# A change to a kernel

A Trainium2 kernel in Tile for eight cores. Each change is traced through the code before it is run; then its result is given, and at the end why.

## The inputs

From the reference program:

~~~python
D_MODEL = 2048
BATCH = 1
SEQ = 512
DEPTH = 1
CONV_WIDTH = D_MODEL // 2
ATTN_WIDTH = D_MODEL - CONV_WIDTH
DIFF_HEAD_DIM = 64
V_HEAD_DIM = 2 * DIFF_HEAD_DIM
N_DIFF_HEADS = ATTN_WIDTH // V_HEAD_DIM
CONV_KERNEL = 31
D_FF = -(-8 * D_MODEL // (3 * 256)) * 256
IN_WIDTH = 2 * CONV_WIDTH + 3 * ATTN_WIDTH
Q_BLOCK = 128
EPS = 1e-6
LN_EPS = 1e-5
kernel_name = "hymba_conformer_conv_diff_attn_swiglu"
_first_inputs = setup_float32
_narrow_inputs = setup_float32
~~~

The reference program's inputs, by name, type and shape, before any split over the cores:

~~~text
x: bfloat16 [1, 512, 2048]
norm1_g: bfloat16 [1, 2048]
w_in: bfloat16 [1, 2048, 5120]
conv_w: bfloat16 [1, 31, 1024]
conv_b: bfloat16 [1, 1024]
conv_ln_g: bfloat16 [1, 1024]
conv_ln_b: bfloat16 [1, 1024]
lam_q1: bfloat16 [1, 64]
lam_k1: bfloat16 [1, 64]
lam_q2: bfloat16 [1, 64]
lam_k2: bfloat16 [1, 64]
subln_g: bfloat16 [1, 128]
w_out: bfloat16 [1, 2048, 2048]
norm2_g: bfloat16 [1, 2048]
w_gate: bfloat16 [1, 2048, 5632]
w_up: bfloat16 [1, 2048, 5632]
w_down: bfloat16 [1, 5632, 2048]
final_g: bfloat16 [2048]
~~~

## The kernel

This version passes the check below. Parts that the changes do not touch are left out, as marked.

~~~python
import numpy as np
import ml_dtypes
import concourse.bass as bass
import concourse.tile as tile
from concourse import mybir
BF = mybir.dt.bfloat16
F32 = mybir.dt.float32
AF = mybir.ActivationFunctionType
OP = mybir.AluOpType
AX = mybir.AxisListType
MESH = ("core_a", "core_b", "hbm")
GROUPS = [list(range(8))]
EPS = 1e-6
LN_EPS = 1e-5
def input_shard_spec():
    return {
        "conv_w": (None, None, MESH),
        "conv_b": (None, MESH),
        "conv_ln_g": (None, MESH),
        "conv_ln_b": (None, MESH),
        "norm2_g": (None, MESH),
        "w_out": (None, None, MESH),
# ... lines 23 to 30 left out
    sel = np.zeros((128, 8, 128), np.float32)
# ... lines 32 to 38 left out
    grp = (p[:, None] // 8 == p[None, :] // 8).astype(np.float32) / 2048
# ... lines 40 to 45 left out
def kernel(tc, ins, outs):
    nc = tc.nc
    V, A, PE, PO, SP = nc.vector, nc.scalar, nc.tensor, nc.gpsimd, nc.sync
# ... lines 49 to 53 left out
    with (
# ... lines 55 to 62 left out
        tc.psum_pool(name="acc", bufs=4) as pacc,
        tc.psum_pool(name="tp", bufs=2) as ptp,
        tc.psum_pool(name="sc", bufs=2) as psc,
    ):
        pid = SP.partition_id()
        pidv = V.partition_id()
        w_in = o2.tile([128, 16, 5, 128], BF, name="w_in", offset=0)
        w_out = wp.tile([128, 16, 256], BF, name="w_out")
        w_g = wp.tile([128, 16, 2, 704], BF, name="w_g")
        w_m = wp.tile([128, 16, 2, 64], BF, name="w_m")
        xt = o1.tile([128, 2, 2048], BF, name="xt", offset=0)
        xown = wp.tile([128, 4, 256], BF, name="xown")
        small = wp.tile([128, 3, 128], BF, name="small")
        selb = wp.tile([8, 4, 128], BF, name="selb")
        sel = wp.tile([128, 8, 128], BF, name="sel")
        grp = wp.tile([128, 128], F32, name="grp")
        vecs = wp.tile([6, 128], BF, name="vecs")
        vecw = wp.tile([31, 128], BF, name="vecw")
        vec1 = wp.tile([16, 128], BF, name="vec1")
        lamv = wp.tile([1, 4, 64], BF, name="lamv")
        fg8 = wp.tile([8, 256], BF, name="fg8")
        ident, maskt, rep = small[:, 0, :], small[:, 1, :], small[:, 2, :]
        x = ins["x"]
        win_v = ins["w_in"][0, :, :].rearrange("(t p) (j c) -> p t j c", p=128, j=5)
        A.dma_start(out=small[:, 0, :], in_=d_small[:, 0:128])
        A.dma_start(out=vec1[:], in_=ins["norm1_g"][:, :].flatten().rearrange("(a b) -> a b", b=128))
        A.dma_start(out=xt[:, 1, :], in_=x[0, 128:256, :])
        A.dma_start(out=vecw[:], in_=ins["conv_w"][0, :, :])
        for t in range(1):
            for c in range(2):
                SP.dma_start(out=xt[:, t, 1024 * c:1024 * c + 1024], in_=x[0, t * 128:(t + 1) * 128, 1024 * c:1024 * c + 1024])
        row = 0
        for nm, n, eng in (("norm2_g", 2, PO), ("conv_b", 1, PO), ("conv_ln_g", 1, PO), ("conv_ln_b", 1, PO), ("subln_g", 1, PO)):
            eng.dma_start(out=vecs[row:row + n, :], in_=ins[nm][:, :].flatten().rearrange("(a b) -> a b", b=128))
            row += n
        PO.dma_start(out=selb[:].rearrange("p a b -> p (a b)"), in_=d_small[0:8, 384:896])
        PO.dma_start(out=small[:, 1:3, :].rearrange("p a b -> p (a b)"), in_=d_small[:, 128:384])
        for i, nm in enumerate(("lam_q1", "lam_k1", "lam_q2", "lam_k2")):
            PO.dma_start(out=lamv[:, i, :], in_=ins[nm][:, :])
        def load_in(js, n):
            for k in range(0, 16, n):
                for j in range(js.start, js.stop):
                    SP.dma_start(out=w_in[:, k:k + n, j, :], in_=win_v[:, k:k + n, j, bass.ds(pid * 128, 128)])
        xown_v = x[0, :, :].rearrange("(t p) c -> p t c", p=128)
        SP.dma_start(out=xown[:, 2:4, :], in_=xown_v[:, 2:4, bass.ds(pid * 256, 256)])
        load_in(slice(0, 2), 4)
        load_in(slice(2, 4), 4)
        load_in(slice(4, 5), 4)
        def load_late():
            PO.memset(w_out[0:1, 0, 0:2], 0.0)
            SP.dma_start(out=w_out[:], in_=ins["w_out"][0, :, :].rearrange("(t p) c -> p t c", p=128))
            SP.dma_start(out=xown[:, 0:2, :], in_=xown_v[:, 0:2, bass.ds(pid * 256, 256)])
            load_gu(0, [0])
            load_gu(1, [0], 0, 2)
        def load_misc():
            PO.memset(sel[0:1, 0, 0:2], 0.0)
            PO.memset(grp[0:1, 0:2], 0.0)
            SP.dma_start(out=fg8[:], in_=ins["final_g"][:].rearrange("(a b) -> a b", b=256))
            SP.dma_start(out=sel[:].rearrange("p a b -> p (a b)"), in_=d_sel[:, :])
            SP.dma_start(out=grp[:], in_=d_grp[:, :])
        def load_wd(a):
            if a == 0:
                PO.memset(w_d[0:1, 0:3, 0:2], 0.0)
                SP.dma_start(out=w_d[:, 0:3, :], in_=ins["w_down"][0, 0:384, :].rearrange("(t p) c -> p t c", p=128))
                return
            PO.memset(w_d[0:1, 3:5, 0:2], 0.0)
            PO.memset(w_d5[0:1, 0, 0:2], 0.0)
            PO.memset(w_d5[64:65, 0, 0:2], 0.0)
            SP.dma_start(out=w_d[:, 3:5, :], in_=ins["w_down"][0, 384:640, :].rearrange("(t p) c -> p t c", p=128))
            wd5 = ins["w_down"][0, 640:704, :].rearrange("p (a b c) -> b p a c", a=2, b=2)
            for b in range(2):
                SP.dma_start(out=w_d5[64 * b:64 * b + 64, :, :], in_=wd5[b])
        def load_gu(q, js, lo=0, hi=4):
            for j in js:
                k0, k1 = 4 * q + lo, 4 * q + hi
                PO.memset(w_g[0:1, k0, j, 0:2], 0.0)
                SP.dma_start(out=w_g[:, k0:k1, j, :],
                             in_=ins[("w_gate", "w_up")[j]][0, 128 * k0:128 * k1, :].rearrange("(t p) c -> p t c", p=128))
        xT = o1.tile([128, 16, 256], BF, name="xT", offset=16384)
        xTb = o1.tile([128, 8, 2, 256], BF, name="xTb", offset=24576)
        xTv = [xT[:], xTb[:].rearrange("p a b c -> p (a b) c")]
        xTo = sp.tile([128, 2, 256], BF, name="xTo")
        ss_src = sp.tile([128, 2], F32, name="ss_src")
        ss_dst = sp.tile([128, 8, 2], F32, name="ss_dst")
        g1o = sp.tile([128, 2], F32, name="g1o")
        junko = sp.tile([128, 256], BF, name="junko")
        junk = o3.tile([128, 2048], BF, name="junk", offset=0)
        ssx = sp.tile([128, 4], F32, name="ssx")
        rsx = sp.tile([128, 4], F32, name="rsx")
        sv = sp.tile([128, 53], F32, name="sv")
        g1, g2, conv_b, ln_g, ln_b, subg, cw = (sv[:, 0:16], sv[:, 16:18], sv[:, 18:19], sv[:, 19:20],
                                                sv[:, 20:21], sv[:, 21:22], sv[:, 22:53])
        cwh = sp.tile([128, 31], F32, name="cwh")
        lnh = sp.tile([128, 2], F32, name="lnh")
        sub8 = sp.tile([128, 1], F32, name="sub8")
        diag = sp.tile([128, 31, 128], BF, name="diag")
        ones = sp.tile([128, 128], BF, name="ones")
        lams = sp.tile([128, 2], F32, name="lams")
        nlam = sp.tile([128, 1], F32, name="nlam")
        fg = sp.tile([128, 256], F32, name="fg")
        hpad = sp.tile([128, 542], BF, name="hpad")
        qT = sp.tile([128, 512], BF, name="qT")
        kT = sp.tile([128, 512], BF, name="kT")
        vt = sp.tile([128, 4, 128], BF, name="vt")
        H = range(2)
        mixT = [[o4.tile([128, 8, 256], BF, name=f"mixT{h}{i}", offset=8192 * h + 4096 * i) for i in range(2)] for h in H]
        hT = [o5.tile([128, 8, 2, 256], BF, name=f"hT{h}", offset=8192 * h) for h in H]
        st_src = [sp.tile([128, 4], F32, name=f"st_src{h}") for h in H]
        st_dst = [sp.tile([128, 8, 4], F32, name=f"st_dst{h}") for h in H]
        xs_src = [sp.tile([128, 2], F32, name=f"xs_src{h}") for h in H]
        xs_dst = [sp.tile([128, 8, 2], F32, name=f"xs_dst{h}") for h in H]
        avg = sp.tile([128, 2], BF, name="avg")
        mconv = [sp.tile([128, 256], BF, name=f"mconv{h}") for h in H]
        mattn = [sp.tile([128, 256], BF, name="mattn")] * 2
        hown = [sp.tile([128, 2, 256], BF, name=f"hown{h}") for h in H]
        fin_src = {}
        V.memset(ones[:], 1.0)
        V.memset(avg[:, 0:1], 1.0 / 1024)
        V.memset(avg[:, 1:2], 1.0 / 2048)
        V.memset(hpad[:, 0:30], 0.0)
        nhalf = sp.tile([128, 4], F32, name="nhalf")
        V.memset(nhalf[:], -0.5)
        def pw(o, i):
            PO.tensor_tensor(out=o, in0=i, in1=nhalf[:, 0:i.shape[1]], op=OP.pow)
        hl = sp.tile([128, 8], BF, name="hl")
        hlx = sp.tile([128, 8], BF, name="hlx")
        V.memset(hlx[:], 0.0)
        def tpf(name):
            return ptp.tile([128, 512], F32, name=name, tag="tp")
        def acc(name):
            return pacc.tile([128, 512], F32, name=name, tag="acc")
        def tps():
            return ptp.tile([128, 1024], BF, name="tpb", tag="tp")
        def scb(name):
            return psc.tile([128, 512], F32, name=name, tag="sc")
        def prep_g1():
            p = tps()
            PE.transpose(p[:, 0:16], vec1[:], ident[0:16, 0:16])
            V.tensor_copy(out=sv[:, 0:16], in_=p[:, 0:16])
        def prep_cw():
            p = tps()
            PE.transpose(p[:, 0:31], vecw[:], ident[0:31, 0:31])
            V.tensor_copy(out=sv[:, 22:53], in_=p[:, 0:31])
            V.tensor_scalar(out=cwh[:], in0=cw, scalar1=0.5, scalar2=None, op0=OP.mult)
        def prep_vec():
            p = tps()
            PE.transpose(p[:, 0:6], vecs[:], ident[0:6, 0:6])
            V.tensor_copy(out=sv[:, 16:22], in_=p[:, 0:6])
            V.tensor_scalar(out=lnh[:], in0=sv[:, 19:21], scalar1=0.5, scalar2=None, op0=OP.mult)
            V.tensor_scalar(out=sub8[:], in0=subg, scalar1=0.8, scalar2=None, op0=OP.mult)
        def prep_lam():
            pl = tpf("pl")
            PE.matmul(pl[:, 0:256], lhsT=ones[0:1, :], rhs=lamv[:].rearrange("p a b -> p (a b)"), start=True, stop=True)
            lsb = rp.tile([128, 4, 64], F32, name="lsb", tag="f32", bufs=6)
            V.tensor_copy(out=lsb[:].rearrange("p a b -> p (a b)"), in_=pl[:, 0:256])
            lamt = rp.tile([128, 4, 64], F32, name="lamt", tag="f32", bufs=6)[:, 0:2, :]
# ... lines 219 to 221 left out
            le = rp.tile([128, 2], F32, name="le")
            A.activation(out=le[:], in_=lams[:], func=AF.Exp)
            lst["le"] = le
        def prep_nlam():
            le = lst["le"]
            V.tensor_tensor(out=nlam[:], in0=le[:, 1:2], in1=le[:, 0:1], op=OP.subtract)
            V.tensor_scalar(out=nlam[:], in0=nlam[:], scalar1=-0.2, scalar2=None, op0=OP.add)
        def prep_fg():
            pf = tpf("pf")
            PE.matmul(pf[:, 0:256], lhsT=rep[0:8, :], rhs=fg8[:], start=True, stop=True)
            A.copy(out=fg[:], in_=pf[:, 0:256])
        def prep_diag(js, eng):
            for j in js:
                eng.tensor_scalar(out=diag[:, j, :], in0=ident, scalar1=cw[:, j:j + 1], scalar2=0.5, op0=OP.mult, op1=OP.mult)
        def hilo(v, n, hl):
            V.tensor_copy(out=hl[:, 0:n], in_=v)
            V.tensor_tensor(out=hl[:, 4:4 + n], in0=v, in1=hl[:, 0:n], op=OP.subtract)
        def hl_row(hl):
            p = tps()
            PE.transpose(p[0:8, 0:128], hl[:], ident)
            row = rp.tile([8, 128], BF, name="row")
            A.copy(out=row[:], in_=p[0:8, 0:128])
            return row
        def bcast(ps, row, n):
            for i in range(n):
                PE.matmul(ps[:, 128 * i:128 * i + 128], lhsT=selb[:, i, :], rhs=row[:], start=True, stop=True)
        def norm_x(t):
            A.activation(out=junk[:], in_=xt[:, t, :], func=AF.Square, accum_out=ssx[:, t:t + 1])
        def rs_x(h):
            v = rsx[:, 2 * h:2 * h + 2]
            if h == 1:
                V.reduce_sum(out=ssx[:, 2:4], in_=ss_dst[:].rearrange("p r f -> p f r"), axis=AX.X)
            V.tensor_scalar(out=v, in0=ssx[:, 2 * h:2 * h + 2], scalar1=1.0 / 2048, scalar2=EPS, op0=OP.mult, op1=OP.add)
            pw(v, v)
        def rs_xb(h):
            rs_xhl(h)
            rs_xrow()
        def rs_xhl(h):
            hilo(rsx[:, 2 * h:2 * h + 2], 2, hlx)
        def rs_xrow():
            lst["x"] = hl_row(hlx)
        def rs_x2(h):
            ps = tpf("prx")
            bcast(ps, lst["x"], 2)
            A.copy(out=rsb[:, 256 * h:256 * h + 256], in_=ps[:, 0:256])
        def xpose(t, hf):
            xpose_cp(t, hf, xpose_pe(t, hf))
        def xpose_pe(t, hf):
            p = pacc.tile([128, 1024], BF, name="xp", tag="acc")
# ... lines 271 to 275 left out
        def xpose_cp(t, hf, pv):
            ks = slice(8 * hf, 8 * hf + 8)
            V.tensor_tensor(out=xT[:, ks, 128 * t:128 * t + 128], in0=pv,
                            in1=g1[:, ks].unsqueeze(2).to_broadcast([128, 8, 128]), op=OP.mult)
        def own_x():
# ... lines 281 to 287 left out
            for t in range(2):
                A.activation(out=junko[:], in_=xown[:, 2 + t, :], func=AF.Square, accum_out=ss_src[:, t:t + 1])
        def own_send(cc, sem):
            inc = cc.remote_dma_broadcast_einops(xTb[:].rearrange("p a b c -> p a (b c)"), xTo[:].rearrange("p b c -> p (b c)"),
                                                 remote_sem=sem, repeat="R p f -> S p R f")
            inc += cc.remote_dma_broadcast_einops(ss_dst[:], ss_src[:], remote_sem=sem, repeat="R p f -> S p R f")
            cc.wait_inc(sem, inc, acquire=[xTb[:], ss_dst[:]])
        def in_mm(h, kt, js):
            for j in js:
                if j < 4:
                    bank, o = inp[h][j // 2], 256 * (j % 2)
                    PE.matmul(bank[:, o:o + 256], lhsT=w_in[:, kt, j, :], rhs=xTv[h][:, kt, :],
                              start=kt == 0 and j % 2 == 0, stop=kt == 15, skip_group_check=True)
                else:
                    for t in range(2):
                        ts = slice(128 * t, 128 * t + 128)
                        PE.matmul(inp[h][2][:, 128 * t:128 * t + 128], lhsT=xTv[h][:, kt, ts], rhs=w_in[:, kt, 4, :],
                                  start=kt == 0 and t == 0, stop=kt == 15, skip_group_check=True)
        def fin_ag(h):
            p = inp[h][0]
            hs = slice(256 * h, 256 * h + 256)
            gs = rp.tile([128, 256], F32, name="gs", tag="f32", bufs=6)
            V.tensor_tensor(out=gs[:], in0=p[:, 256:512], in1=rsb[:, hs], op=OP.mult)
            th = rp.tile([128, 256], F32, name="th", tag="f32", bufs=6)
            A.activation(out=th[:], in_=gs[:], func=AF.Tanh, scale=0.5)
            ar = rp.tile([128, 256], F32, name="ar", tag="f32", bufs=6)
            V.tensor_tensor(out=ar[:], in0=p[:, 0:256], in1=rsb[:, hs], op=OP.mult)
            lst["ag"] = (th, ar)
        def fin_ag_b(h):
            th, ar = lst["ag"]
            V.scalar_tensor_tensor(out=hpad[:, 30 + 256 * h:286 + 256 * h], in0=th[:], scalar=1.0, in1=ar[:],
                                   op0=OP.add, op1=OP.mult)
        def fin_qk(h):
            hs = slice(256 * h, 256 * h + 256)
            for j, dst in enumerate((qT, kT)):
                V.tensor_tensor(out=dst[:, hs], in0=inp[h][1][:, 256 * j:256 * j + 256], in1=rsb[:, hs], op=OP.mult)
        def fin_v(h):
            for t in range(2):
                g = 2 * h + t
                A.activation(out=vt[:, g, :], in_=inp[h][2][:, 128 * t:128 * t + 128], func=AF.Copy, scale=rsx[:, g:g + 1])
# ... lines 328 to 330 left out
        NPE = (17, 0)
        NDV = (26, 20)
        side = {}
        def conv_dve(h, lo, hi):
            if lo == NPE[h]:
                side[h] = [rp.tile([128, 256], F32, name=f"cd{i}", bufs=1) for i in range(2)]
            for j in range(lo, hi):
                cd = side[h][(j - NPE[h]) % 2]
                src = hpad[:, j + 256 * h:j + 256 * h + 256]
                if j == NPE[h]:
                    V.tensor_scalar(out=cd[:], in0=src, scalar1=cwh[:, j:j + 1], scalar2=conv_b, op0=OP.mult, op1=OP.add)
                elif j == NPE[h] + 1:
                    V.tensor_scalar(out=cd[:], in0=src, scalar1=cwh[:, j:j + 1], scalar2=None, op0=OP.mult)
                else:
                    V.scalar_tensor_tensor(out=cd[:], in0=src, scalar=cwh[:, j:j + 1], in1=cd[:], op0=OP.mult, op1=OP.add)
            if hi == NDV[h]:
                a, b = side[h]
                V.tensor_tensor(out=a[:], in0=a[:], in1=b[:], op=OP.add)
        def conv_pool(h, lo, hi):
            if lo == NDV[h]:
                side[h, 1] = rp.tile([128, 256], F32, name="cp", bufs=1)
            cp = side[h, 1]
            for j in range(lo, hi):
                src = hpad[:, j + 256 * h:j + 256 * h + 256]
                m = cp if j == NDV[h] else rp.tile([128, 256], F32, name="cm", bufs=4)
                A.activation(out=m[:], in_=src, func=AF.Copy, scale=cwh[:, j:j + 1])
                if j > NDV[h]:
                    PO.tensor_tensor(out=cp[:], in0=cp[:], in1=m[:], op=OP.add)
# ... lines 359 to 365 left out
        def conv_evac(h):
            pc = cst.get(h)
            c32 = rp.tile([128, 256], F32, name="c32", tag="f32", bufs=6)
            c16 = [rp.tile([128, 256], BF, name=f"c16{i}", bufs=1) for i in range(2)]
# ... lines 370 to 379 left out
            cst[h] = (c32, c16, pc)
        def conv_stats(h, cc, sem):
            c32, c16, pc = cst[h]
            ps = tpf("pst")
# ... lines 384 to 387 left out
            inc = cc.remote_dma_broadcast_einops(st_dst[h][:], st_src[h][:], remote_sem=sem, repeat="R p f -> S p R f")
            cc.wait_inc(sem, inc, acquire=[st_dst[h][:]])
        def conv_ln_a(h):
            tk = rp.tile([128, 4], F32, name="tk")
            m2 = rp.tile([128, 2], F32, name="m2")
# ... lines 393 to 398 left out
        def conv_ln_b(h):
            tk = lst[h]
            V.scalar_tensor_tensor(out=tk[:, 0:2], in0=tk[:, 0:2], scalar=-1.0, in1=tk[:, 2:4], op0=OP.mult, op1=OP.mult)
            hilo(tk[:], 4, hl)
        def conv_ln_t(h):
            lst["row"] = hl_row(hl)
        def conv_ln_c(h):
            c32, c16, pc = cst[h]
            ps = tpf("pst3")
            bcast(ps, lst["row"], 4)
            d = rp.tile([128, 256], F32, name="d", tag="f32", bufs=6)
            V.tensor_tensor(out=d[:], in0=ps[:, 256:512], in1=c32[:], op=OP.mult)
            V.tensor_tensor(out=d[:], in0=ps[:, 0:256], in1=d[:], op=OP.add)
            lst[h] = d
        def conv_ln_d(h, cc, sem):
            d = lst[h]
            t2 = rp.tile([128, 256], F32, name="t2", tag="f32", bufs=6)
            A.activation(out=t2[:], in_=d[:], func=AF.Tanh, bias=lnh[:, 1:2], scale=lnh[:, 0:1])
            dz = rp.tile([128, 256], F32, name="dz", tag="f32", bufs=6)
            V.tensor_scalar(out=dz[:], in0=d[:], scalar1=lnh[:, 0:1], scalar2=lnh[:, 1:2], op0=OP.mult, op1=OP.add)
            d = dz
            V.scalar_tensor_tensor(out=mconv[h][:], in0=t2[:], scalar=1.0, in1=d[:], op0=OP.add, op1=OP.mult)
            inc = cc.remote_dma_broadcast_einops(mixT[h][0][:], mconv[h][:], remote_sem=sem, repeat="R p f -> S p R f")
            cc.wait_inc(sem, inc, acquire=[mixT[h][0][:]])
        ast = {}
        def scores(qt):
            scores_mm(qt)
            scores_sm(qt)
        def scores_mm(qt):
            n = 128 * (qt + 1)
            ps = [acc("s0"), acc("s1")] if qt != 2 else [scb("s0"), scb("s1")]
            for c in range(2):
                r = slice(64 * c, 64 * c + 64)
                PE.matmul(ps[c][:, 0:n], lhsT=qT[r, 128 * qt:128 * qt + 128], rhs=kT[r, 0:n], start=True, stop=False)
            for c in range(2):
                PE.matmul(ps[c][:, n - 128:n], lhsT=ident, rhs=maskt, start=False, stop=True)
            ast[qt] = ps
        def scores_sm(qt):
            ps = ast[qt]
            n = 128 * (qt + 1)
            mx = rp.tile([128, 2], F32, name="mx")
            pr = rp.tile([128, 2, 512], BF, name="pr")
            ssum = rp.tile([128, 2], F32, name="ssum")
            rc = rp.tile([128, 2], F32, name="rc")
            for c in range(2):
                V.reduce_max(out=mx[:, c:c + 1], in_=ps[c][:, 0:n], axis=AX.X)
            V.tensor_scalar(out=mx[:], in0=mx[:], scalar1=-0.125, scalar2=None, op0=OP.mult)
            for c in range(2):
                A.activation(out=pr[:, c, 0:n], in_=ps[c][:, 0:n], func=AF.Exp, bias=mx[:, c:c + 1], scale=0.125,
                             accum_out=ssum[:, c:c + 1])
            ast[qt] = (pr, rc, ssum)
        def probs(qt):
            n = 128 * (qt + 1)
            pr, rc, ssum = ast[qt]
            dgp = rp.tile([128, 128], BF, name="dgp")
            V.reciprocal(out=rc[:], in_=ssum[:])
            V.scalar_tensor_tensor(out=rc[:, 1:2], in0=rc[:, 1:2], scalar=ssum[:, 0:1], in1=nlam[:], op0=OP.mult, op1=OP.mult)
            V.tensor_scalar(out=dgp[:], in0=ident, scalar1=rc[:, 1:2], scalar2=None, op0=OP.mult)
            ast[qt] = (pr, rc, dgp)
        def pT(qt):
            pr, rc, dgp = ast[qt]
            n = qt + 1
            p = tpf("paT")
            for b in range(n):
                bs = slice(128 * b, 128 * b + 128)
                PE.matmul(p[:, bs], lhsT=pr[:, 0, bs], rhs=ident, start=True, stop=False)
                PE.matmul(p[:, bs], lhsT=pr[:, 1, bs], rhs=dgp[:], start=False, stop=True)
            aT = rp.tile([128, 4, 128], BF, name="aT")
            A.copy(out=aT[:, 0:n, :].rearrange("p a b -> p (a b)"), in_=p[:, 0:128 * n])
            ast[qt] = (aT, rc)
        def pv(qt):
# ... lines 470 to 476 left out
            if qt % 2 == 0:
                ast["so"] = rp.tile([128, 2], F32, name="so")
            so = ast["so"][:, qt % 2:qt % 2 + 1]
            jo = rp.tile([128, 128], BF, name="jo")
            on = rp.tile([128, 128], BF, name="on")
            A.activation(out=jo[:], in_=po, func=AF.Square, scale=rc[:, 0:1], accum_out=so)
            ast[qt] = (po, so, on, rc)
        def pv_rs(h):
            so = ast["so"]
            V.tensor_scalar(out=so[:], in0=so[:], scalar1=1.0 / 128, scalar2=EPS, op0=OP.mult, op1=OP.add)
            pw(so[:], so[:])
        def pvn(qt):
            po, so, on, rc = ast[qt]
            V.tensor_scalar(out=on[:], in0=po, scalar1=so, scalar2=rc[:, 0:1], op0=OP.mult, op1=OP.mult)
            ast[qt] = on
        def oT(qt):
            p = tps()
            PE.transpose(p[:, 0:128], ast[qt][:], ident)
            h, q = qt // 2, qt % 2
            V.tensor_scalar(out=mattn[h][:, 128 * q:128 * q + 128], in0=p[:, 0:128], scalar1=sub8[:], scalar2=None, op0=OP.mult)
        def attn_send(h, cc, sem):
            inc = cc.remote_dma_broadcast_einops(mixT[h][1][:], mattn[h][:], remote_sem=sem, repeat="R p f -> S p R f")
            cc.wait_inc(sem, inc, acquire=[mixT[h][1][:]])
        rst = {}
        xst = {}
        def out_proj(h, part, first):
            if first:
                rst[h] = [acc("pout"), acc("pout")]
            for ct in range(2):
                ps = rst[h][ct]
                if first:
                    for t in range(2):
                        PE.matmul(ps[:, 128 * t:128 * t + 128], lhsT=xown[:, 2 * h + t, 128 * ct:128 * ct + 128], rhs=ident,
                                  start=t == 0, stop=False, skip_group_check=True)
                for kt in range(8 * part, 8 * part + 8):
                    PE.matmul(ps[:, 0:256], lhsT=w_out[:, kt, 128 * ct:128 * ct + 128], rhs=mixT[h][part][:, kt - 8 * part, :],
                              start=False, stop=not first and kt % 8 == 7, skip_group_check=True)
        def x2_evac(h):
            pss = rst[h]
            x2 = rp.tile([128, 2, 256], BF, name="x2", bufs=1)
            sq = rp.tile([128, 2, 256], BF, name="sq", bufs=1)
            V.tensor_scalar(out=hown[h][:, 0, :], in0=pss[0][:, 0:256], scalar1=g2[:, 0:1], scalar2=None, op0=OP.mult)
            A.activation(out=hown[h][:, 1, :], in_=pss[1][:, 0:256], func=AF.Copy, scale=g2[:, 1:2])
            for ct in range(2):
                A.activation(out=sq[:, ct, :], in_=pss[ct][:, 0:256], func=AF.Square)
            for ct in range(2):
                V.tensor_copy(out=x2[:, ct, :], in_=pss[ct][:, 0:256])
            xst[h] = (x2, sq)
        def x2_send(h, cc, sem):
            xst["inc"] = cc.remote_dma_broadcast_einops(hT[h][:].rearrange("p a b c -> p a (b c)"),
                                                 hown[h][:].rearrange("p b c -> p (b c)"),
                                                 remote_sem=sem, repeat="R p f -> S p R f")
        def x2_stats(h, cc, sem):
            x2, sq = xst[h]
            inc = xst["inc"]
            ps = tpf("pxs")
            for t in range(2):
                for ct in range(2):
                    PE.matmul(ps[:, t:t + 1], lhsT=sq[:, ct, 128 * t:128 * t + 128], rhs=avg[:, 1:2], start=ct == 0, stop=ct == 1)
            A.copy(out=xs_src[h][:], in_=ps[:, 0:2])
            inc += cc.remote_dma_broadcast_einops(xs_dst[h][:], xs_src[h][:], remote_sem=sem, repeat="R p f -> S p R f")
            cc.wait_inc(sem, inc, acquire=[hT[h][:], xs_dst[h][:]])
        def x2_tok(h):
            x2, sq = xst[h]
# ... lines 541 to 545 left out
        def x2_rs(h):
            tk = rp.tile([128, 2], F32, name="tkx")
            V.reduce_sum(out=tk[:], in_=xs_dst[h][:].rearrange("p r f -> p f r"), axis=AX.X)
            V.tensor_scalar(out=tk[:], in0=tk[:], scalar1=EPS, scalar2=None, op0=OP.add)
            pw(tk[:], tk[:])
            rst[h] = tk
        def x2_rs_b(h):
            x2_rs_hl(h)
            x2_rs_row()
        def x2_rs_hl(h):
            hilo(rst[h][:], 2, hlx)
        def x2_rs_row():
            xst["row"] = hl_row(hlx)
        def x2_rs_c(h):
            row = xst["row"]
            ps = tpf("pxr2")
            bcast(ps, row, 2)
            rs = rp.tile([128, 256], F32, name="rs")
            A.copy(out=rs[:], in_=ps[:, 0:256])
            rst[h] = rs
        gst = {}
        def gu(h, c):
            gu_mm(h, c)
            gu_ev(h, c)
        def gu_mm(h, c, js=H, ks=range(16)):
            hv = hT[h][:].rearrange("p a b c -> p (a b) c")
            if 0 in js and 0 in ks:
                gst[h, c] = acc("pgu")
            ps = gst[h, c]
            if c < 5:
                for j in js:
                    for kt in range(16):
                        PE.matmul(ps[:, 256 * j:256 * j + 256], lhsT=w_g[:, kt, j, 128 * c:128 * c + 128], rhs=hv[:, kt, :],
                                  start=kt == 0, stop=kt == 15)
            else:
                for kt in ks:
                    PE.matmul(ps[:, 0:256], lhsT=w_m[:, kt, :, :].rearrange("p a b -> p (a b)"), rhs=hv[:, kt, :], start=kt == 0, stop=kt == 15)
        def gu_t(t, c):
            h, o = t // 2, 128 * (t % 2)
            hv = hT[h][:].rearrange("p a b c -> p (a b) c")
            ps = acc("pgt")
            for j in range(2):
                for kt in range(16):
                    PE.matmul(ps[:, 128 * j:128 * j + 128], lhsT=w_g[:, kt, j, 128 * c:128 * c + 128], rhs=hv[:, kt, o:o + 128],
                              start=kt == 0, stop=kt == 15)
            rsl = rst[h][:, o:o + 128]
            gp, tg, up = (rp.tile([128, 256], F32, name=nm, tag="f32", bufs=6)[:, 0:128] for nm in ("gp", "tg", "up"))
            V.tensor_tensor(out=gp, in0=ps[:, 0:128], in1=rsl, op=OP.mult)
            A.activation(out=tg, in_=gp, func=AF.Tanh, scale=0.5)
            V.scalar_tensor_tensor(out=up, in0=ps[:, 128:256], scalar=0.5, in1=rsl, op0=OP.mult, op1=OP.mult)
            V.scalar_tensor_tensor(out=gp, in0=tg, scalar=1.0, in1=gp, op0=OP.add, op1=OP.mult)
            V.tensor_tensor(out=act[:, c, 128 * t:128 * t + 128], in0=gp, in1=up, op=OP.mult)
        def gu_ev(h, c):
            rs = rst[h]
            hs = slice(256 * h, 256 * h + 256)
            ps = gst[h, c]
            if c < 5:
                n, gsl, usl = 128, ps[:, 0:256], ps[:, 256:512]
                rsl = rs[:]
            else:
                n, gsl, usl = 64, ps[0:64, 0:256], ps[64:128, 0:256]
                rsl = rs[64:128, :]
            gp = rp.tile([128, 256], F32, name="gp", tag="f32", bufs=6)
            tg = rp.tile([128, 256], F32, name="tg", tag="f32", bufs=6)
            up = rp.tile([128, 256], F32, name="up", tag="f32", bufs=6)
            V.tensor_tensor(out=gp[0:n, :], in0=gsl, in1=rs[0:n, :], op=OP.mult)
            A.activation(out=tg[0:n, :], in_=gp[0:n, :], func=AF.Tanh, scale=0.5)
            if c < 5:
                V.scalar_tensor_tensor(out=up[:], in0=usl, scalar=0.5, in1=rsl, op0=OP.mult, op1=OP.mult)
            else:
                up2 = rp.tile([128, 256], F32, name="up2", bufs=1)
                V.scalar_tensor_tensor(out=up2[64:128, :], in0=usl, scalar=0.5, in1=rsl, op0=OP.mult, op1=OP.mult)
                A.copy(out=up[0:64, :], in_=up2[64:128, :])
            V.scalar_tensor_tensor(out=gp[0:n, :], in0=tg[0:n, :], scalar=1.0, in1=gp[0:n, :], op0=OP.add, op1=OP.mult)
            PO.tensor_tensor(out=act[0:n, c, hs], in0=gp[0:n, :], in1=up[0:n, :], op=OP.mult)
            if c == 5:
                A.copy(out=act[64:128, c, hs], in_=act[0:64, c, hs])
        def down(t, a, mid=None):
            ts = slice(128 * t, 128 * t + 128)
            pss = [acc("pd"), acc("pd")]
            last5 = a == 0
            def five():
                for b in range(2):
                    PE.matmul(pss[b][:], lhsT=act[64 * b:64 * b + 64, 5, ts], rhs=w_d5[64 * b:64 * b + 64, a, :],
                              start=not last5, stop=last5)
            if not last5:
                five()
            order = [(b, kt) for b in range(2) for kt in range(5)]
            if a == 0:
                order = [(b, kt) for b in range(2) for kt in range(4)] + [(0, 4), (1, 4)]
            for b, kt in order:
                q = 2 * a + b
                PE.matmul(pss[b][:], lhsT=act[:, kt, ts], rhs=w_d[:, kt, 512 * q:512 * q + 512],
                          start=last5 and kt == 0, stop=not last5 and kt == 4)
            if last5:
                five()
            for b in range(2):
                q = 2 * a + b
                o = part[t][:, 512 * q:512 * q + 512]
                if t == 3:
                    V.tensor_tensor(out=o, in0=pss[b][:], in1=zpad[:, 512 * q:512 * q + 512], op=OP.add)
                elif b == 0:
                    A.copy(out=o, in_=pss[b][:])
                else:
                    V.tensor_copy(out=o, in_=pss[b][:])
                if mid is not None and b == 0:
                    mid()
            if t < 3 and a == 1:
                dst = part[t][:, bass.ds(pidv * 256, 256)]
                V.tensor_tensor(out=dst, in0=dst, in1=x2tok[:, t, :], op=OP.add)
        def rs_send(t, cc, sem):
            inc = cc.remote_dma_broadcast_einops(rec[t][:], part[t][:], remote_sem=sem, rearrange="R (S t) (g c) -> S (t g) R c",
                                                 sizes=dict(g=8))
            cc.wait_inc(sem, inc, acquire=[rec[t][:]])
        NG = (4, 2, 2)
        NO = (0, 4, 6)
        def rs_part(a, cc, sem):
            inc = cc.remote_dma_broadcast_einops(rech[a][:], part[3][:, 256 * NO[a]:256 * (NO[a] + NG[a])], remote_sem=sem,
                                                 rearrange="R (S t) c -> S (R t) c")
            cc.wait_inc(sem, inc, acquire=[rech[a][:]])
        fst = {}
        def fin_tot(t):
            tot = rp.tile([128, 256], F32, name="tot")
            fst[t] = tot
            return tot
        def fin_sum(t, hs=H):
            tot = fst[t] if t in fst else fin_tot(t)
            for h in hs:
                cs = slice(128 * h, 128 * h + 128)
                V.reduce_sum(out=tot[:, cs], in_=rec[t][:, :, cs].rearrange("p r c -> p c r"), axis=AX.X)
        def fin_part(a):
            if a == 0:
                fst[3] = scb("pfin")
            for g in range(NG[a]):
                PE.matmul(fst[3][:, 0:256], lhsT=sel[:, NO[a] + g, :], rhs=rech[a][:, 256 * g:256 * g + 256],
                          start=a == 0 and g == 0, stop=a == 2 and g == 1)
        def fin_norm(t):
            fs = rp.tile([128, 1], F32, name="fs")
            fj = rp.tile([128, 256], BF, name="fj")
            src = fst[t][:, 0:256]
            A.activation(out=fj[:], in_=src, func=AF.Square, accum_out=fs[:])
            fst[t] = (src, fs)
        def fin_rs(t):
            src, fs = fst[t]
            fr = rp.tile([128, 1], F32, name="fr")
            p2 = scb("pfs")
            PE.matmul(p2[:, 0:1], lhsT=grp[:], rhs=fs[:], start=True, stop=True)
            V.tensor_scalar(out=fr[:], in0=p2[:, 0:1], scalar1=EPS, scalar2=None, op0=OP.add)
            pw(fr[:], fr[:])
            return fr
        def fin_scale(t):
            src, fs = fst[t]
            fr = fin_rs(t)
            fin_src[t] = rp.tile([128, 256], BF, name="fin_src")
            V.scalar_tensor_tensor(out=fin_src[t][:], in0=src, scalar=fr[:], in1=fg[:], op0=OP.mult, op1=OP.mult)
        def fin_out(t, a, b):
            SP.dma_start(out=out[0, 128 * t:128 * t + 128, :].rearrange("(r t) (g c) -> (t g) r c", r=8, g=8)[:, a:b, :],
                         in_=fin[t][:, a:b, :])
        def fin_send(ts, cc, sem):
            inc = 0
            for t in ts:
                inc += cc.remote_dma_broadcast_einops(fin[t][:], fin_src[t][:], remote_sem=sem, repeat="R p f -> S p R f")
            cc.wait_inc(sem, inc, acquire=[fin[t][:] for t in ts])
            for t in ts:
                fin_out(t, 0, 8)
        def fin_late(t, cc, sy, sr):
            src = fst[t][:, 0:256]
            y = rp.tile([128, 256], BF, name="fin_src")
            V.tensor_tensor(out=y[:], in0=src, in1=fg[:], op=OP.mult)
            inc = cc.remote_dma_broadcast_einops(yall[:], y[:], remote_sem=sy, repeat="R p f -> S p R f")
            cc.wait_inc(sy, inc, acquire=[yall[:]])
            fin_norm(t)
            fr = fin_rs(t)
            inc = cc.remote_dma_broadcast_einops(frall[:], fr[:], remote_sem=sr, repeat="R p f -> S p R f")
            cc.wait_inc(sr, inc, acquire=[frall[:]])
            for h in range(2):
                for r in range(4 * h, 4 * h + 4):
                    if r % 4 == 3:
                        A.activation(out=fin[t][:, r, :], in_=yall[:, r, :], func=AF.Copy, scale=frall[:, r, :])
                    else:
                        V.tensor_scalar(out=fin[t][:, r, :], in0=yall[:, r, :], scalar1=frall[:, r, :], scalar2=None, op0=OP.mult)
                fin_out(t, 4 * h, 4 * h + 4)
        E = mybir.EngineType
        with tc.manual_schedule(engines={E.PE, E.DVE, E.Activation, E.Pool}):
            outs1 = [b[:] for h in H for b in (*mixT[h], hT[h], st_dst[h], xs_dst[h])] + [xTb[:], ss_dst[:]]
            with tc.collective(replica_groups=GROUPS, shared_outs=outs1, sems=9) as cc:
                S = cc.sems
                def dummies(n):
                    w = tpf("warm")
                    for _ in range(n):
                        PE.matmul(w[:, 0:128], lhsT=ones[:], rhs=ones[:], start=True, stop=True)
                dummies(24)
                xp = [xpose_pe(0, 0)]
# ... lines 739 to 749 left out
                rsb = o3.tile([128, 512], F32, name="rsb", offset=4096)
                inp1 = [scb("pvA"), acc("pagA"), acc("pqkA")]
                inp[0] = (inp1[1], inp1[2], inp1[0])
                ga, qk, vv = (0, 1), (2, 3), (4,)
                prep_diag(range(4), PO)
                rs_x(0)
                prep_diag(range(4, 16), PO)
                prep_diag(range(16, 17), V)
                inp1 = [scb("pagB"), None, None]
                inp[1] = inp1
                for kt in range(16):
# ... lines 761 to 775 left out
                conv_dve(0, 17, 26)
                conv_pool(0, 26, 31)
                prep_nlam()
                conv(0, 0, 17)
# ... lines 780 to 827 left out
                pv_rs(0)
                inp1[1] = acc("pqkB")
                for kt in range(7):
                    in_mm(1, kt, qk)
# ... lines 832 to 842 left out
                load_gu(1, [0], 2, 4)
                load_gu(2, [0])
                load_gu(3, [0], 0, 2)
                conv_dve(1, 0, 9)
                conv_pool(1, 20, 25)
                out_proj(0, 0, True)
                out_proj(0, 1, False)
                x2_evac(0)
                x2_send(0, cc, S[3])
                for kt in range(10, 16):
                    in_mm(1, kt, qk)
                x2_stats(0, cc, S[3])
                load_gu(3, [0], 2, 4)
                for q in range(4):
                    load_gu(q, [1])
                fin_qk(1)
                conv_dve(1, 9, 14)
                inp1[2] = scb("pvB")
                for kt in range(16):
                    in_mm(1, kt, (4,))
                fin_v(1)
                act = o3.tile([128, 6, 512], BF, name="act", offset=0)
                x2tok = o3.tile([128, 4, 256], BF, name="x2tok", offset=6144)
                part = [o2.tile([128, 2048], BF, name=f"part{t}", offset=4096 * t) for t in range(4)]
                zpad = o2.tile([128, 2048], BF, name="zpad", offset=16384)
                w_d = o1.tile([128, 5, 2048], BF, name="w_d", offset=0)
                w_d5 = o1.tile([128, 2, 512], BF, name="w_d5", offset=20480)
                x2_rs(0)
                conv_pool(1, 25, 28)
                scores_mm(3)
                scores_mm(2)
                scores_sm(3)
                x2_rs_hl(0)
                scores_sm(2)
                gu_mm(0, 0, [0])
                conv_dve(1, 14, 16)
                probs(3)
                probs(2)
                conv_dve(1, 16, 20)
                x2_rs_row()
                conv_pool(1, 28, 31)
                gu_mm(0, 1, [0])
                x2_rs_c(0)
                pT(3)
                pT(2)
                conv_evac(1)
                gu_mm(0, 2, [0])
                conv_stats(1, cc, S[4])
                load_wd(0)
                pv(2)
                pv(3)
                pv_rs(1)
                gu_mm(0, 0, [1])
                conv_ln_a(1)
                pvn(2)
                pvn(3)
                gu_ev(0, 0)
                conv_ln_b(1)
                gu_mm(0, 1, [1])
                oT(2)
                conv_ln_t(1)
                oT(3)
                attn_send(1, cc, S[6])
                gu_ev(0, 1)
                gu_mm(0, 2, [1])
                conv_ln_c(1)
                conv_ln_d(1, cc, S[5])
                load_wd(1)
                load_misc()
                gu_mm(0, 3, [0])
                gu_ev(0, 2)
                gu_mm(0, 3, [1])
                x2_tok(0)
                V.memset(zpad[:], 0.0)
                gu_ev(0, 3)
                out_proj(1, 1, True)
                out_proj(1, 0, False)
                x2_evac(1)
                x2_send(1, cc, S[7])
                for q in range(4):
                    for j in range(2):
                        PO.tensor_copy(out=w_m[:, 4 * q:4 * q + 4, j, :], in_=w_g[:, 4 * q:4 * q + 4, j, 640:704])
                gu_mm(0, 4, [0])
                x2_stats(1, cc, S[7])
                x2_tok(1)
                gu_mm(0, 4, [1])
                prep_fg()
                x2_rs(1)
                gu_ev(0, 4)
                gu_mm(0, 5)
                x2_rs_hl(1)
                gu_mm(1, 5, ks=range(8))
                x2_rs_row()
                gu_ev(0, 5)
                V.tensor_copy(out=zpad[:, bass.ds(pidv * 256, 256)], in_=x2tok[:, 3, :])
            rec = [o4.tile([128, 8, 256], BF, name=f"rec{t}", offset=4096 * t) for t in range(3)]
            rech = [o4.tile([128, 256 * NG[a]], BF, name=f"rech{a}", offset=12288 + 512 * NO[a]) for a in range(3)]
            fin = [o1.tile([128, 8, 256], BF, name=f"fin{t}", offset=24576 + 4096 * t) for t in range(2)]
            fin += [o5.tile([128, 8, 256], BF, name=f"fin{t}", offset=8192 * (t - 2)) for t in range(2, 4)]
            yall = o5.tile([128, 8, 256], BF, name="yall", offset=4096)
            frall = sp.tile([128, 8, 1], F32, name="frall")
            outs2 = [b[:] for b in rec + rech + fin[0:3] + [yall, frall]]
            with tc.collective(replica_groups=GROUPS, shared_outs=outs2, sems=10) as cc:
                S = cc.sems
                gu_mm(1, 5, ks=range(8, 16))
                x2_rs_c(1)
                gu_ev(1, 5)
                down(0, 0)
                down(0, 1)
                rs_send(0, cc, S[0])
                down(1, 0)
                down(1, 1)
                rs_send(1, cc, S[1])
                fin_sum(0)
                fin_norm(0)
                gu(1, 0)
                fin_scale(0)
                gu_t(2, 1)
                fin_sum(1)
                fin_norm(1)
                gu_t(2, 2)
                gu_t(2, 3)
# ... lines 965 to 969 left out
                fin_send([0, 1], cc, S[5])
                gu_t(3, 1)
                fin_sum(2)
                fin_norm(2)
                gu_t(3, 2)
                gu_t(3, 3)
                fin_scale(2)
                fin_send([2], cc, S[6])
                gu_t(3, 4)
                down(3, 0)
                rs_part(0, cc, S[3])
                down(3, 1, lambda: rs_part(1, cc, S[4]))
                rs_part(2, cc, S[9])
                fin_part(0)
                fin_part(1)
                fin_part(2)
                fin_late(3, cc, S[7], S[8])
~~~

## The check

Each version is built for the chip and then run in the instruction-level simulator with its race detector on. The run must end, and the outputs must be finite and agree with the reference within bounds. A version can fail by a data race, a semaphore race, a deadlock, NaN or inf, wrong values, a read of memory that it has not written, or a refusal by the build. The simulator fills memory that was never written with NaN and refuses most reads of bytes that still belong to an earlier tile. Tile gives a tile its slot at its first write; tiles of one tag take their slots in the order in which the code first writes them, while other ready work may be reordered; a deadlock over slots is found when the kernel is built.

## Change 1, to the kernel above

~~~diff
--- before.py
+++ after.py
@@ -180,6 +180,7 @@
         V.memset(avg[:, 0:1], 1.0 / 1024)
         V.memset(avg[:, 1:2], 1.0 / 2048)
         V.memset(hpad[:, 0:30], 0.0)
+        epst = sp.tile([128, 2], F32, name="epst")
         nhalf = sp.tile([128, 4], F32, name="nhalf")
         V.memset(nhalf[:], -0.5)
         def pw(o, i):
@@ -624,7 +625,17 @@
             ts = slice(128 * t, 128 * t + 128)
             pss = [acc("pd"), acc("pd")]
             last5 = a == 0
+            w_dp = w_d[:].rearrange("p k (g c) -> p k g c", g=8)
             def five():
+                if t == 3:
+                    for b in range(2):
+                        q = 2 * a + b
+                        o = pss[b][:].rearrange("p (a b g c) -> p a b g c", a=2, b=2, g=2)
+                        for bb in range(2):
+                            w = w_d5[64 * bb:64 * bb + 64, :, :].rearrange("p a (g c) -> p a g c", g=2)[:, :, :, 64 * q:64 * q + 64]
+                            PE.matmul(o[:, :, bb, :, :], lhsT=act[64 * bb:64 * bb + 64, 5, ts], rhs=w,
+                                      start=not last5 and bb == 0, stop=last5, skip_group_check=True)
+                    return
                 for b in range(2):
                     PE.matmul(pss[b][:], lhsT=act[64 * b:64 * b + 64, 5, ts], rhs=w_d5[64 * b:64 * b + 64, a, :],
                               start=not last5, stop=last5)
@@ -635,7 +646,8 @@
                 order = [(b, kt) for b in range(2) for kt in range(4)] + [(0, 4), (1, 4)]
             for b, kt in order:
                 q = 2 * a + b
-                PE.matmul(pss[b][:], lhsT=act[:, kt, ts], rhs=w_d[:, kt, 512 * q:512 * q + 512],
+                w = w_d[:, kt, 512 * q:512 * q + 512] if t < 3 else w_dp[:, kt, :, 64 * q:64 * q + 64]
+                PE.matmul(pss[b][:], lhsT=act[:, kt, ts], rhs=w, skip_group_check=t == 3,
                           start=last5 and kt == 0, stop=not last5 and kt == 4)
             if last5:
                 five()
@@ -676,9 +688,12 @@
         def fin_part(a):
             if a == 0:
                 fst[3] = scb("pfin")
-            for g in range(NG[a]):
-                PE.matmul(fst[3][:, 0:256], lhsT=sel[:, NO[a] + g, :], rhs=rech[a][:, 256 * g:256 * g + 256],
-                          start=a == 0 and g == 0, stop=a == 2 and g == 1)
+                fst[4] = acc("pfin2")
+            for q in range(NG[a] // 2):
+                o = fst[3][:, 64 * q + 32 * NO[a]:64 * q + 32 * NO[a] + 64] if a < 2 else fst[4][:, 0:64]
+                for g in range(8):
+                    PE.matmul(o, lhsT=sel[:, g, :], rhs=rech[a][:, 512 * q + 64 * g:512 * q + 64 * g + 64],
+                              start=a != 1 and q == 0 and g == 0, stop=g == 7, skip_group_check=True)
         def fin_norm(t):
             fs = rp.tile([128, 1], F32, name="fs")
             fj = rp.tile([128, 256], BF, name="fj")
@@ -708,23 +723,37 @@
             cc.wait_inc(sem, inc, acquire=[fin[t][:] for t in ts])
             for t in ts:
                 fin_out(t, 0, 8)
-        def fin_late(t, cc, sy, sr):
-            src = fst[t][:, 0:256]
-            y = rp.tile([128, 256], BF, name="fin_src")
-            V.tensor_tensor(out=y[:], in0=src, in1=fg[:], op=OP.mult)
-            inc = cc.remote_dma_broadcast_einops(yall[:], y[:], remote_sem=sy, repeat="R p f -> S p R f")
-            cc.wait_inc(sy, inc, acquire=[yall[:]])
-            fin_norm(t)
-            fr = fin_rs(t)
+        def fin_la(cc, sem):
+            y = rp.tile([128, 256], BF, name="fin_src")[:, 0:192]
+            fj = rp.tile([128, 256], BF, name="fj")[:, 0:192]
+            V.tensor_tensor(out=y, in0=fst[3][:, 0:192], in1=fg[:, 0:192], op=OP.mult)
+            A.activation(out=fj, in_=fst[3][:, 0:192], func=AF.Square, accum_out=fs3[:, 0:1])
+            inc = cc.remote_dma_broadcast_einops(yall[0][:], y, remote_sem=sem, repeat="R p f -> S p R f")
+            cc.wait_inc(sem, inc, acquire=[yall[0][:]])
+        def fin_lb(cc, sem, sr):
+            y = rp.tile([128, 256], BF, name="fin_src")[:, 0:64]
+            fj = rp.tile([128, 256], BF, name="fj")[:, 0:64]
+            A.activation(out=fj, in_=fst[4][:, 0:64], func=AF.Square, accum_out=fs3[:, 1:2])
+            V.tensor_tensor(out=y, in0=fst[4][:, 0:64], in1=fg[:, 192:256], op=OP.mult)
+            inc = cc.remote_dma_broadcast_einops(yall[1][:], y, remote_sem=sem, repeat="R p f -> S p R f")
+            cc.wait_inc(sem, inc, acquire=[yall[1][:]])
+            p2 = scb("pfs")
+            for i in range(2):
+                PE.matmul(p2[:, 0:1], lhsT=grp[:], rhs=fs3[:, i:i + 1], start=i == 0, stop=i == 1)
+            sd = rp.tile([128, 1], F32, name="sd")
+            A.activation(out=sd[:], in_=p2[:, 0:1], func=AF.Sqrt, bias=epst[:, 0:1])
+            fr = rp.tile([128, 1], F32, name="fr")
+            V.reciprocal(out=fr[:], in_=sd[:])
             inc = cc.remote_dma_broadcast_einops(frall[:], fr[:], remote_sem=sr, repeat="R p f -> S p R f")
             cc.wait_inc(sr, inc, acquire=[frall[:]])
             for h in range(2):
-                for r in range(4 * h, 4 * h + 4):
-                    if r % 4 == 3:
-                        A.activation(out=fin[t][:, r, :], in_=yall[:, r, :], func=AF.Copy, scale=frall[:, r, :])
-                    else:
-                        V.tensor_scalar(out=fin[t][:, r, :], in0=yall[:, r, :], scalar1=frall[:, r, :], scalar2=None, op0=OP.mult)
-                fin_out(t, 4 * h, 4 * h + 4)
+                for i, cs in enumerate((slice(0, 192), slice(192, 256))):
+                    for r in range(4 * h, 4 * h + 4):
+                        if r % 4 == 3:
+                            A.activation(out=fin[3][:, r, cs], in_=yall[i][:, r, :], func=AF.Copy, scale=frall[:, r, :])
+                        else:
+                            V.tensor_scalar(out=fin[3][:, r, cs], in0=yall[i][:, r, :], scalar1=frall[:, r, :], scalar2=None, op0=OP.mult)
+                fin_out(3, 4 * h, 4 * h + 4)
         E = mybir.EngineType
         with tc.manual_schedule(engines={E.PE, E.DVE, E.Activation, E.Pool}):
             outs1 = [b[:] for h in H for b in (*mixT[h], hT[h], st_dst[h], xs_dst[h])] + [xTb[:], ss_dst[:]]
@@ -849,6 +878,7 @@
                 out_proj(0, 1, False)
                 x2_evac(0)
                 x2_send(0, cc, S[3])
+                conv_pool(1, 25, 28)
                 for kt in range(10, 16):
                     in_mm(1, kt, qk)
                 x2_stats(0, cc, S[3])
@@ -868,7 +898,7 @@
                 w_d = o1.tile([128, 5, 2048], BF, name="w_d", offset=0)
                 w_d5 = o1.tile([128, 2, 512], BF, name="w_d5", offset=20480)
                 x2_rs(0)
-                conv_pool(1, 25, 28)
+                conv_pool(1, 28, 31)
                 scores_mm(3)
                 scores_mm(2)
                 scores_sm(3)
@@ -880,7 +910,6 @@
                 probs(2)
                 conv_dve(1, 16, 20)
                 x2_rs_row()
-                conv_pool(1, 28, 31)
                 gu_mm(0, 1, [0])
                 x2_rs_c(0)
                 pT(3)
@@ -901,10 +930,10 @@
                 gu_mm(0, 1, [1])
                 oT(2)
                 conv_ln_t(1)
+                gu_ev(0, 1)
+                gu_mm(0, 2, [1])
                 oT(3)
                 attn_send(1, cc, S[6])
-                gu_ev(0, 1)
-                gu_mm(0, 2, [1])
                 conv_ln_c(1)
                 conv_ln_d(1, cc, S[5])
                 load_wd(1)
@@ -934,15 +963,18 @@
                 gu_mm(1, 5, ks=range(8))
                 x2_rs_row()
                 gu_ev(0, 5)
-                V.tensor_copy(out=zpad[:, bass.ds(pidv * 256, 256)], in_=x2tok[:, 3, :])
+                V.tensor_copy(out=zpad[:].rearrange("p (q g c) -> p q g c", q=4, g=8)[:, :, bass.ds(pidv, 1), :],
+                              in_=x2tok[:, 3, :].rearrange("p (q g c) -> p q g c", q=4, g=1))
+                V.memset(epst[:, 0:1], EPS)
             rec = [o4.tile([128, 8, 256], BF, name=f"rec{t}", offset=4096 * t) for t in range(3)]
             rech = [o4.tile([128, 256 * NG[a]], BF, name=f"rech{a}", offset=12288 + 512 * NO[a]) for a in range(3)]
             fin = [o1.tile([128, 8, 256], BF, name=f"fin{t}", offset=24576 + 4096 * t) for t in range(2)]
             fin += [o5.tile([128, 8, 256], BF, name=f"fin{t}", offset=8192 * (t - 2)) for t in range(2, 4)]
-            yall = o5.tile([128, 8, 256], BF, name="yall", offset=4096)
+            yall = [o5.tile([128, 8, 192], BF, name="yalla", offset=4096), o5.tile([128, 8, 64], BF, name="yallb", offset=7168)]
+            fs3 = sp.tile([128, 2], F32, name="fs3")
             frall = sp.tile([128, 8, 1], F32, name="frall")
-            outs2 = [b[:] for b in rec + rech + fin[0:3] + [yall, frall]]
-            with tc.collective(replica_groups=GROUPS, shared_outs=outs2, sems=10) as cc:
+            outs2 = [b[:] for b in rec + rech + fin[0:3] + yall + [frall]]
+            with tc.collective(replica_groups=GROUPS, shared_outs=outs2, sems=11) as cc:
                 S = cc.sems
                 gu_mm(1, 5, ks=range(8, 16))
                 x2_rs_c(1)
@@ -976,11 +1008,13 @@
                 fin_scale(2)
                 fin_send([2], cc, S[6])
                 gu_t(3, 4)
+                A.activation(out=epst[:, 1:2], in_=epst[:, 0:1], func=AF.Sqrt)
                 down(3, 0)
                 rs_part(0, cc, S[3])
                 down(3, 1, lambda: rs_part(1, cc, S[4]))
                 rs_part(2, cc, S[9])
                 fin_part(0)
                 fin_part(1)
+                fin_la(cc, S[7])
                 fin_part(2)
-                fin_late(3, cc, S[7], S[8])
+                fin_lb(cc, S[10], S[8])
~~~

### Trace

1. Hunks in order.
 - `epst` [128,2] F32 is declared in `sp`.
 - `down`: for t = 3 the columns are permuted through `w_dp`, and `five` gains a branch (`pss[b]`, `w_d5`, `act`).
 - `fin_part`: loops over q and g; new bank `pfin2`, tag acc.
 - `fin_late` becomes `fin_la` and `fin_lb` (`fs3`, `yall[0]`, `yall[1]`, S[7], S[10], S[8], Sqrt).
 - `conv_pool(1, 25, 28)` and `(1, 28, 31)` move earlier; `gu_ev(0, 1)` and `gu_mm(0, 2, [1])` move ahead of `oT(3)`.
 - `zpad` takes the new column order; `epst` gets a memset.
 - `yall` is split, and sems goes from 10 to 11.
 - Sqrt is warmed after `gu_t(3, 4)`, and `fin_la` goes before `fin_part(2)`.

2. `epst`: is column 0 written before its readers? `V.memset(epst[:, 0:1], EPS)` precedes the second collective. The warm activation reads column 0 and writes column 1; `fin_lb` reads column 0 as bias. The memset closes it.

3. Column order in `down(3, a)`. `w_dp[:, kt, :, 64 * q:64 * q + 64]` gives 8 x 64 = 512 moving columns, the bank's width. Bank column 64g + c holds model column 256g + 64q + c.
 - In `five`, `w_d5[64*bb + p, a', 256g' + c]` came from `"p (a b c) -> b p a c"`, so it is model column 1024a' + 512bb + 256g' + c, that is block 4a' + 2bb + g'.
 - The output view `(a b g c)` puts it at 256a' + 128bb + 64g' + c, which is 64 times that block, plus c. Both sides are [2, 2, 64], 256 columns.
 - For q = 0, 2 and 3 the result is the same with only the 64q offset changing. Values agree.

4. Accumulate flags in `down(3, ...)`. With a = 0, `start=last5 and kt == 0` opens each bank over 512 columns, and `five` adds with start False.
 - With a = 1, `five` goes first: bb = 0 has start True, clearing the 2 KiB bank's bits and writing its 256 columns; bb = 1 finds clear bits on the other 256 and overwrites. The five full matmuls then add. The sums are right if each write lands alone.

5. Does each write land alone? The old lines were `PE.matmul(pss[b][:], lhsT=act[64 * b:64 * b + 64, 5, ts], ...)`: partitions 0-63 into `pss[0]`, partitions 64-127 into `pss[1]`. One row tile per bank.
 - The new inner loop, at b = 0: bb = 0 uses `act[0:64]`, row tile 0, into `pss[0]`; bb = 1 uses `act[64:128]`, row tile 64, into `pss[0]` as well. At b = 1 the same pair hits `pss[1]`.
 - The contraction is 64 rows in both, so the two occupy disjoint row groups. The Trainium skill's TensorE page says such matmuls run concurrently, starting about 4 ns apart; each streams 256 columns, over 100 ns warm, so the pair overlaps.
 - The outputs span 128 partitions, so all four quadrants of that bank are shared. Disjoint columns do not help: the skill's PSUM page keys collisions on bank and quadrant, and states that different row tiles may not access one PSUM bank at the same time, with software left to synchronise them. It reports an error at four or more columns per matmul.

6. Does anything separate that pair? Between bb = 0 and bb = 1 there is no other PE instruction in the loop and no other engine reads the bank. Both are TensorE writes, so Tile adds only queue order, which does not suffice across row tiles. `skip_group_check=True` concerns groups, not ordering.
 - The pair at b = 0, bb = 1 and b = 1, bb = 0 changes bank, and is harmless.
 - `scores_mm` is a useful contrast: row halves c = 0 and c = 1 go to `ps[0]` and `ps[1]`, separate banks, and the following mask matmul uses all 128 rows, so it shares row groups with both.
 - So four unordered pairs arise, two per call of `down(3, a)`. This is a PSUM bank conflict.

7. `fin_part`. `rech[0]` is 1024 wide: q = 0 and 1 write `fst[3]` columns 0:64 and 64:128. a = 1 writes 128:192 (32*4 = 128). a = 2 writes `fst[4][:, 0:64]`.
 - The start at a = 0, q = 0, g = 0 clears the bank's bits, so later column ranges overwrite and then add over g. a = 2 opens its own bank. All use 128 rows, so no row tiles differ.
 - `pfin2` takes an acc slot at its first write, in `fin_part(2)`, after the `pd` tiles have been copied to `part[3]`, which `rs_part` sends. No slot cycle.
 - `rs_part(1)` runs as `mid` after b = 0 of a = 1, when q = 2 (columns 1024:1536) is written. That is exactly its slice.

8. `zpad`: `(q g c)` with q = 4, g = 8, c = 64, slot g = pid receives `x2tok[:, 3, 64q + c]`. `down` adds `zpad[:, 512q:512q+512]` in the same order. The earlier `V.memset(zpad[:], 0.0)` fills the rest.

9. `fin_la` and `fin_lb`. `fg[:, 0:192]` and `fg[:, 192:256]` match the two banks. `fs3[:, 0:1]` and `[:, 1:2]` are each written by an `accum_out` before the two `grp` matmuls, which add into one column (start at i = 0). Then sqrt(mean + EPS) and reciprocal.
 - `fin_la` reads `fst[3]` while PE may write `fst[4]`: different banks.
 - `yalla` covers 4096 to 7168 and `yallb` 7168 to 8192, between `fin[2]` (0 to 4096) and `fin[3]` (from 8192). Column slices 0:192 and 192:256 of `fin[3]` are both written before each `fin_out`.
 - The removed wait on one `yall` is replaced by waits on `yall[0]` with S[7] and on `yall[1]` with S[10]; S[8] stays for `frall`. Eleven semaphores cover index 10.

10. Moves. `conv_pool(1, 25, 28)` reads `hpad` columns 281 to 538, within the range that the earlier `conv_pool(1, 20, 25)` and `conv_dve(1, 0, 9)` read between them, up to 534, plus a few more columns of the same 256-wide write at 286:542. `cp` exists since j = 20. `cm` has four buffers, each freed by the Pool add. `conv_evac(1)` still follows.
 - `oT(3)` later only lengthens the life of one `on` tile; `attn_send(1, ...)` still follows both halves.
 - Lines of `conv`, `conv_evac`, `conv_ln_a`, `conv_stats`, `fin_ag`, `x2_tok` and `xpose_pe` are partly absent and no conclusion rests on them.

11. Weighing. The column bookkeeping, flags, tails and semaphores hold up. The fault is step 5: adjacent matmuls from row tiles 0 and 64 into the same PSUM bank, with no ordering beyond the queue, certain on every schedule because PE order is the code's order. The forecast is a reported PSUM conflict in `down(3, 0)`, met before any output is compared. What remains uncertain is whether the simulator models overlap between row tiles; if it does not, the values would come out right.

Verdict before the run: it fails with a data race (chance of passing: 37 in 100).

### Result

The version failed with a data race.

~~~text
concourse.bass_interp.WorkerRaceCondition: Worker process crashed during simulation: 1 (exit code 1), 3 (exit code 1), 4 (exit code 1), 6 (exit code 1), 7 (exit code 1), 8 (exit code 1)
Worker 1 raised bass_rust.PsumBankConflict: PSUM bank conflict (core 0): PE WRITE(pd_1994) and the earlier PE WRITE(pd_1994) both use PSUM bank 3, partitions 0-31, and nothing orders them: the earlier instruction is PE instruction #2069 and engine PE is only synchronized with PE instructions through #2047. PSUM collision: two Tensor Engine matmuls from different row tiles (stationary operands at SBUF partitions 0 and 64, tiling mode 64x128) write the same PSUM bank quadrant (partitions 0-127 and 0-127) without ordering. The PE array runs different row tiles of one tiling mode concurrently; on  [cut]
Prior Instruction I-2006 :  PE Matmult out=[dt.float32@pd_1994_set:[[512, 128], [256, 2], [1, 128]]] in=[dt.bfloat16@w_d5_925_set:[[1024, 64], [256, 4], [1, 64]], dt.bfloat16@act_917_set+2944:[[3072, 64], [1, 128]]] start_tensor_calc=False stop_tensor_calc=True tile_size=(64, 128) tile_position=(0, 0) ldweights=False  layer=timed_kernel
Current Instruction I-2007 :  PE Matmult out=[dt.float32@pd_1994_set+128:[[512, 128], [256, 2], [1, 128]]] in=[dt.bfloat16@w_d5_925_set+65536:[[1024, 64], [256, 4], [1, 64]], dt.bfloat16@act_917_set+199552:[[3072, 64], [1, 128]]] start_tensor_calc=False stop_tensor_calc=True tile_size=(64, 128) tile_position=(64, 0) ldweights=False  update:S[PE_88]+=12 layer=timed_kernel
Prior Instruction Traceback:
File "kernel.py", line 1012, in kernel
down(3, 0)
File "kernel.py", line 653, in down
five()
File "kernel.py", line 636, in five
PE.matmul(o[:, :, bb, :, :], lhsT=act[64 * bb:64 * bb + 64, 5, ts], rhs=w,
Current I
~~~

## Trying a fix

Steps 5 and 6 found this. I-2006 and I-2007, tile_position (0, 0) and (64, 0), are bb = 0 and 1 writing `pd_1994` in bank 3. A repair must give every writer of the bank one row tile: `a5`, zero-padded, contracts all 128 rows.

~~~diff
--- before.py
+++ after.py
@@ -633,6 +633,6 @@
                         o = pss[b][:].rearrange("p (a b g c) -> p a b g c", a=2, b=2, g=2)
                         for bb in range(2):
-                            w = w_d5[64 * bb:64 * bb + 64, :, :].rearrange("p a (g c) -> p a g c", g=2)[:, :, :, 64 * q:64 * q + 64]
-                            PE.matmul(o[:, :, bb, :, :], lhsT=act[64 * bb:64 * bb + 64, 5, ts], rhs=w,
+                            w = w_d5[:, :, :].rearrange("p a (g c) -> p a g c", g=2)[:, :, :, 64 * q:64 * q + 64]
+                            PE.matmul(o[:, :, bb, :, :], lhsT=a5[:, bb, :], rhs=w,
                                       start=not last5 and bb == 0, stop=last5, skip_group_check=True)
                     return
@@ -898,4 +898,5 @@
                 w_d = o1.tile([128, 5, 2048], BF, name="w_d", offset=0)
                 w_d5 = o1.tile([128, 2, 512], BF, name="w_d5", offset=20480)
+                a5 = o1.tile([128, 2, 128], BF, name="a5", offset=22528)
                 x2_rs(0)
                 conv_pool(1, 28, 31)
@@ -980,4 +981,8 @@
                 x2_rs_c(1)
                 gu_ev(1, 5)
+                V.memset(a5[0:64, 1, :], 0.0)
+                V.memset(a5[64:128, 0, :], 0.0)
+                V.tensor_copy(out=a5[0:64, 0, :], in_=act[0:64, 5, 384:512])
+                V.tensor_copy(out=a5[64:128, 1, :], in_=act[64:128, 5, 384:512])
                 down(0, 0)
                 down(0, 1)
~~~

All writers of the t = 3 banks now use 128 rows, so queue order suffices. The zero half of `a5` cancels the other half of the finite `w_d5`, keeping the sums. `a5` takes 512 bytes at 22528, after `w_d5` and below `fin[0]` at 24576, over the dead `xT`. The risks are a left-out tile at that offset, or a later fault in the new tail, which the first run never reached; both seem small. Chance of passing: 83 in 100.

The patched version passed the check.

The pass confirms that the shared-bank fault is gone and that the tail the first run never reached passes too; the patched version was not run on a chip. The patch cures the fault. One wording is too strong: "must give every writer of the bank one row tile"; separate banks, or a real wait between the row tiles, would also do. It gives up row-tile overlap and adds four Vector writes and, over the dead `xT`, a tile of 512 bytes per partition. The printed code shows no second place to mend.

## Why change 1 failed

The rule comes from the Trainium skill's PSUM page: different row tiles must not write one PSUM bank quadrant at once, and queue order does not prevent it. Before the change, half `b` of `w_d5` went only to `pss[b]`, so each bank met one 64-row tile.

The same overlap is a fault on a chip: the page reports error 1004 at four or more fp32 columns per matmul. This program was not run there.

The trace in hindsight. Steps 5 and 6 decided it and hold. The run stopped at the first of the four pairs.

Step 10 is false in one number: "read between them, up to 534". `conv_pool(1, 20, 25)` ends at j = 24, whose slice is 280:536, so the last column is 535. The conclusion stands, since the new columns up to 538 still lie inside what 286:542 writes. Step 10 also lists `fin_ag` among the functions that are partly absent, though its body is printed in full, and `conv`, of which no line is printed at all; nothing rests on either.

Step 11's doubt is settled as far as the race detector goes: it reports two matmuls from different row tiles of one tiling mode that write one PSUM bank quadrant without ordering. The patched version leaves the `fin_part`, `zpad`, `fin_la`, `fin_lb` and moved-call changes in place, so its pass supports the conclusions of steps 7 to 10 in the simulator, together and not each alone.

To carry over. When a matmul with fewer than 128 contraction rows is split or re-targeted, list the row tile and PSUM bank of every pair of matmuls that only the queue orders, neighbours first: two row tiles of one tiling mode must not write the same bank quadrant without ordering, even at disjoint columns.
